# A change to a kernel

A Trainium2 kernel in raw Bass. Each change is traced through the code before it is run; then its result is given, and at the end why.

## The inputs

From the reference program:

~~~python
D_MODEL = 1024
BATCH = 1
SEQ = 256
DEPTH = 1
HEAD_DIM = 64
MIX_WIDTH = D_MODEL
ATT_HEADS = 8
GDN_HEADS = 8
ATT_WIDTH = ATT_HEADS * HEAD_DIM
GDN_WIDTH = GDN_HEADS * HEAD_DIM
MOBA_BLOCK = 256
MOBA_TOPK = 3
MOBA_QCHUNK = 32
GDN_CHUNK = 64
CONV_WIDTH = 4
D_FF = 4 * D_MODEL
REL_BUCKETS = 32
REL_MAX_EXACT = 16
REL_MAX_DIST = 128
EPS = 1e-6
IN_SIZES = [ATT_WIDTH, ATT_WIDTH, ATT_WIDTH, 3 * GDN_WIDTH, GDN_WIDTH, GDN_HEADS, GDN_HEADS]
IN_COLS = sum(IN_SIZES)
CONV_WIDTH_2 = D_MODEL
CONV_K = 3
RET_HEADS = 4
RET_QK_DIM = D_MODEL // RET_HEADS
RET_V_DIM = 2 * RET_QK_DIM
RET_QK = RET_HEADS * RET_QK_DIM
RET_V = RET_HEADS * RET_V_DIM
CHUNK = 128
ROPE_BASE = 10000.0
D_FF_2 = -(-8 * D_MODEL // (3 * 256)) * 256
IN_SIZES_2 = (CONV_WIDTH_2, CONV_WIDTH_2, CONV_WIDTH_2, RET_QK, RET_QK, RET_V, RET_V, D_MODEL, D_MODEL)
N_IN = sum(IN_SIZES_2)
_drawn_inputs = setup_inputs
def setup_inputs(seed=0):
    out = dict(first_inputs(seed))
    for name, value in second_inputs(seed + 1).items():
        if name != "x":
            out[name + "_2"] = value
    return out
def setup_inputs(seed=0):
    import zlib
    import numpy as np
    out = dict(_drawn_inputs(seed))
    spreads = {}
    factors = {'g_ret_2': 6.306, 'g_ffn_2': 3.732}
    for name, (base, spread) in spreads.items():
        noise = np.random.default_rng([zlib.crc32(name.encode()), seed]).standard_normal(out[name].shape)
        drawn = base * np.exp(spread * noise) if base else spread * noise
        out[name] = __import__('jax').numpy.asarray(drawn.astype(out[name].dtype))
    for name, factor in factors.items():
        out[name] = (out[name] * factor).astype(out[name].dtype)
    return out
~~~

## The kernel

This version passes the check below. Parts that the changes do not touch are left out, as marked.

~~~python
import math
from contextlib import ExitStack
import numpy as np
import concourse.bass as bass
from concourse import mybir
F32 = mybir.dt.float32
FR = mybir.dt.float32r
ALU = mybir.AluOpType
ACT = mybir.ActivationFunctionType
AXX = mybir.AxisListType.X
EPS = 1e-6
S = 256
# ... lines 13 to 24 left out
BASE = 8
LEVELS = (8, 16, 32)
def level_mask(s):
# ... lines 28 to 30 left out
    return (low | (i == j)).astype(np.float32)
def table_gdn():
    i = np.arange(128)[:, None]
    j = np.arange(128)[None, :]
    same = i // BASE == j // BASE
# ... lines 36 to 41 stand in the diff
    half[:, 192:256] = np.tile(same[0:64, 0:64], (2, 1))
    half[:, 256:320] = np.tile(np.eye(64), (2, 1))
    parts.append(half)
    return np.ascontiguousarray(np.concatenate(parts, 1))
def table_onehot():
    t = np.zeros((32, 384), np.float32)
# ... lines 48 to 110 left out
class Line:
    def __init__(self, sem):
        self.sem, self.at, self.strict = sem, {}, False
    def begin(self, e):
        self.e, self.n, self.met, self.arrivals = e, 0, {}, {}
    def tick(self, *names):
        self.n += 1
        for name in names:
            self.at[name] = self.n
        return 1
    def mark(self, name):
        self.at[name] = self.n
    def wait_ge(self, by, name):
        value = by.at[name] if self.strict else by.at.get(name, 1)
        if value and self.met.get(by, 0) < value:
            self.met[by] = value
            self.e.wait_ge(by.sem, value)
    def wait_dma(self, sem, value=16):
        if self.arrivals.get(sem, 0) < value:
            self.arrivals[sem] = value
            self.e.wait_ge(sem, value)
# ... lines 132 to 136 left out
def bc(a, n):
    return a.unsqueeze(2).broadcast_to([128, a.shape[1], n])
# ... lines 139 to 142 left out
def heads(a):
    return a.rearrange("p (h n) -> p h n", n=64)
# ... lines 145 to 148 left out
def quarters(a):
    return a.rearrange("p (a s) -> p a s", a=4)
# ... lines 151 to 158 left out
def memory(nc, top):
    M = Memory()
    def sb(stack, name, shape, dt=F32):
        return stack.enter_context(nc.sbuf_tensor("t_" + name, shape, dt))
    M.banks = top.enter_context(nc.psum_tensor("banks", [128, 8, 512], F32))
    M.bank = [M.banks[:, i, :] for i in range(8)]
    M.raw = sb(top, "raw", [128, RR, U])
    M.wh = sb(top, "wh", [128, HR, U], FR)
    M.wl = sb(top, "wl", [128, HR, U], FR)
    M.hx = sb(top, "hx", [128, 8, 2, S], FR)
    M.hh, M.hl = M.hx[:, :, 0, :], M.hx[:, :, 1, :]
    M.x = sb(top, "x", [128, 2, D])
    M.xt = sb(top, "xt", [128, 2, D])
    M.ident = sb(top, "ident", [128, 128])
    M.small = sb(top, "small", [128, 256])
    st = M.st = sb(top, "st", [128, 128])
    M.half = sb(top, "half", [128, 128])
    hold = sb(top, "hold", [128, 2048])
    M.wbc = hold[:, 0:1024]
    M.rest = M.wbc.rearrange("p (i n) -> p i n", i=2)
    M.junk, M.junk2 = hold[:, 1024:1536], hold[:, 1536:2048]
    M.ms, M.mp, M.part, M.xpart = st[:, 0:2], st[:, 2:4], st[:, 4:8], st[:, 8:12]
    M.lg, M.sp = st[:, 16:24], st[:, 24:32]
    M.mv, M.rs = st[:, 40:44].rearrange("p (n w) -> p n w", w=2), st[:, 44:46]
    with ExitStack() as p1:
        cin = M.cin = sb(p1, "cin", [128, 12, S + 3])
        cout = M.cout = sb(p1, "cout", [128, 12, S])
        tm = M.tm = sb(p1, "tm", [128, 2, 1536])
        kb = M.kb = sb(p1, "kb", [128, 2, 512])
        M.dU = sb(p1, "dU", [128, 16, 128])
        M.AT = hold[:].rearrange("p (s n) -> p s n", n=128)
        tab = M.tab = sb(p1, "tab", [128, 10, 128])
        gs = M.gs = sb(p1, "gs", [128, 256])
        M.rbc = sb(p1, "rbc", [128, S])[:]
        cin1 = cin[:].rearrange("p a b -> p (a b)")
        cout1 = cout[:].rearrange("p a s -> p (a s)")
        M.ng8 = kb[:, 0, 0:384]
        M.xT = cout1[:, 0:8 * S]
        M.X = cin1[:, 0:1024].rearrange("p (s n) -> p s n", s=16)
        M.sq = cin1[:, 0:2048]
        M.zz = cin1[:, 2048:3072].rearrange("p (t n) -> p t n", t=2)
        M.nearby = M.xt[:].rearrange("p t (s n) -> p (t s) n", n=128)
        M.XT = M.xt[:, 0, :].rearrange("p (s n) -> p s n", n=64)
# ... lines 202 to 212 stand in the diff
        M.ea, M.beta, M.graw, M.gcum = gs[:, 48:56], gs[:, 56:72], gs[:, 72:88], gs[:, 88:104]
        M.fold = gs[:, 208:224]
        M.eg, M.kdx, M.rn, M.so = gs[:, 104:120], gs[:, 120:136], gs[:, 136:168], gs[:, 176:192]
        M.ab_ = M.ng8[:, 0:128].rearrange("p (s i) -> p s i", i=BASE)
        M.xc = M.ng8[:, 128:256].rearrange("p (s i) -> p s i", i=BASE)
# ... lines 218 to 225 stand in the diff
        with ExitStack() as pa:
            M.qT = sb(pa, "qT", [128, 4, S])
            M.kTa = sb(pa, "kTa", [128, 4, S])
            M.va = sb(pa, "va", [128, 2, 512])
            M.P = sb(pa, "P", [128, 2, 384])
            M.PT = sb(pa, "PT", [128, 2, 384])
# ... lines 232 to 241 stand in the diff
        M.rl = sb(p2, "rl", [128, 2, 512])
        M.sqb = sb(p2, "sqb", [128, 2, 512])
        M.mh = sb(p2, "mh", [128, 6, S], FR)
        M.ml = sb(p2, "ml", [128, 6, S], FR)
    with ExitStack() as p3:
        M.ya = sb(p3, "ya", [128, 2, D])
        M.Dm = sb(p3, "Dm", [128, 4, 512])
# ... lines 249 to 260 left out
        M.gt = sb(p3, "gt", [128, 4, S])
        M.rt = sb(p3, "rt", [128, 2, 512])
        M.ry = sb(p3, "ry", [128, 4, S])
        M.rh = sb(p3, "rh", [128, 4, S], FR)
        M.Dh, M.Dl = (sb(p3, n, [128, 2, 512], FR) for n in ("Dh", "Dl"))
        M.vh, M.vl = (sb(p3, n, [128, 2, 512], FR) for n in ("vh", "vl"))
        M.rlo = sb(p3, "rlo", [128, 4, S], FR)
        M.sg = sb(p3, "sg", [128, 2, 2, 512])
        M.gh = sb(p3, "gh", [128, 8, S], FR)
        M.gl_ = sb(p3, "gl_", [128, 8, S], FR)
        M.bn = sb(p3, "bn", [128, 2, 8])
    with ExitStack() as p4:
        M.gl = sb(p4, "gl", [128, 2, 512])
        M.gsum = sb(p4, "gsum", [128, 2, 512])
        M.usum = sb(p4, "usum", [128, 2, 512])
        M.gtail = sb(p4, "gtail", [128, 2, 512])
        M.utail = sb(p4, "utail", [128, 2, 512])
        M.fh = sb(p4, "fh", [128, 4, S], FR)
        M.fl = sb(p4, "fl", [128, 4, S], FR)
    return M
def build(nc, A, out):
    with ExitStack() as top:
        M = memory(nc, top)
        PE, AC, DV, PO = (Line(top.enter_context(nc.semaphore(n + "_done"))) for n in ("pe", "act", "dve", "pool"))
        raw_in = [top.enter_context(nc.semaphore(f"raw_in{i}")) for i in range(RR)]
        LD = {n: top.enter_context(nc.semaphore("in_" + n)) for n in (
            "x0", "x1", "small", "ident", "tab", "onehot", "neg", "rbT", "scr", "skew", "post_mix", "post_mlp",
            "dist", "rope", "g_final", "pre", "wab", *(f"T{h}" for h in range(8)), *(f"xT{p}" for p in range(4)),
            *(f"W{i}_{p}" for i, n in PIECES.items() for p in range(n - 1)))}
        s_out = top.enter_context(nc.semaphore("out_written"))
        at = {}
        H, W = (M.hh, M.hl), (M.wh, M.wl)
        bank, st, gs, tab, ident = M.bank, M.st, M.gs, M.tab, M.ident
        acc = [[0, 1], [2, 3]]
        TAPS = [("tap", a, 3) for a in range(8)]
# ... lines 296 to 298 left out
        def tensor(e):
# ... lines 300 to 302 left out
            def take(tile, b=None):
                if b is None:
                    b = 4 + turn[0] % 4
                    turn[0] += 1
                at[tile] = b
                return b
            def opened(b):
                if free[b]:
                    q.wait_ge(*free[b])
            def drain(b, by, name):
                free[b] = (by, name)
# ... lines 314 to 317 left out
            def all_of(by, name):
                return lambda k: q.wait_ge(by, name)
            def transpose(o, i):
                q.wait_dma(LD["ident"])
                return e.transpose(o, i, ident[:])
# ... lines 323 to 382 left out
            def a_unit(kind, name, act, arrived, ks, outs, first, last, hooks={}):
# ... lines 384 to 387 left out
                nk, ncb = len(ks), len(outs[0])
# ... lines 389 to 433 left out
            def c_block(name, arrived, drains, mid=None, banks=(None, None)):
# ... lines 435 to 441 left out
            def constants(n):
                q.wait_ge(PO, "half")
                for i in range(n):
                    e.matmul(bank[3][:, 0:128], M.half[:], M.half[:], start=True, stop=True)
# ... lines 446 to 474 left out
            def gates_unit():
                b = take("ab", 1)
                opened(b)
                q.wait_ge(PO, "wab")
# ... lines 479 to 486 left out
            def bias_row():
                b = take("bias", 0)
                opened(b)
                q.wait_dma(LD["onehot"])
                q.wait_dma(LD["rbT"])
                e.matmul(bank[b][0:8, 0:384], M.rb, M.oh, start=True, stop=True).then_inc(q.sem, q.tick("bias"))
                drain(b, DV, "row")
            def roots():
# ... lines 495 to 497 left out
                for t in range(2):
                    q.wait_ge(PO, ("rstd", "in", t))
# ... lines 500 to 503 left out
            def gates():
                b = take("gates")
                opened(b)
                q.wait_ge(AC, "ab")
                q.wait_ge(DV, "fold")
                for c in range(2):
                    m = e.matmul(bank[b][:, c * 16:c * 16 + 16], M.ab[:, c * 128:c * 128 + 128], M.fold, start=True,
# ... lines 511 to 537 stand in the diff
                    b = take("sums")
                    opened(b)
                    q.wait_dma(LD["tab"])
                    q.wait_ge(DV, "graw")
                    e.matmul(bank[b][:, 0:16], M.triu, M.graw, start=True, stop=True)
                    e.matmul(bank[b][:, 16:32], M.ones, M.graw, start=True, stop=True).then_inc(q.sem, q.tick("sums"))
                    drain(b, DV, "kdx0")
                    for g in range(4):
# ... lines 546 to 549 left out
                            m = e.matmul(bank[b][:, i * 128:i * 128 + 128],
                                         M.graw[:, s:s + 1].broadcast_to([128, 128]), M.triu, start=True, stop=True)
                        m.then_inc(q.sem, q.tick(("decay", g)))
# ... lines 553 to 569 stand in the diff
                q.wait_ge(DV, ("qk", 1))
                q.wait_ge(AC, ("qk", 3))
                for b in bs:
                    opened(b)
                for w, b in enumerate(bs):
                    r = slice(64 * w, 64 * w + 64)
                    e.matmul(bank[b][:, 0:128], M.qT[r, p, 0:128], M.kTa[r, p, 0:128], start=True, stop=True)
                for w, b in enumerate(bs):
                    r = slice(64 * w, 64 * w + 64)
                    e.matmul(bank[b][:, 128:384], M.qT[r, p, 128:256], M.kTa[r, p, :], start=True,
                             stop=True).then_inc(q.sem, q.tick(("S", 2 * p + w)))
                    drain(b, DV, ("P", 2 * p + w))
            def att_turn(p):
                for h in (2 * p, 2 * p + 1):
# ... lines 584 to 589 left out
                    drain(b, AC, ("PT", h))
            def att_out(p):
                b = take(("PV", p), 3)
                opened(b)
                q.wait_ge(AC, ("PT", 2 * p + 1))
                q.wait_ge(AC, ("va", 1))
                for i, (o, n) in enumerate((((0, 256), (0, 256)), ((128, 256), (256, 384)))):
                    for h in (2 * p, 2 * p + 1):
                        p0 = 64 * (h % 2)
                        m = e.matmul(bank[b][p0:p0 + 64, o[0]:o[1]], M.va[:, i, h * 64:h * 64 + 64],
                                     M.PTs[h % 4][:, n[0]:n[1]], start=i == 0, stop=i == 1)
                m.then_inc(q.sem, q.tick(("PV", p)))
# ... lines 602 to 608 stand in the diff
                for i in range(2):
# ... lines 610 to 619 stand in the diff
                    drain(b, DV, ("dq", g + w))
            b_unit(("qk", 2), AC, ("qk", 2))
# ... lines 622 to 692 left out
            def cross(c):
# ... lines 694 to 699 left out
                m.then_inc(q.sem, q.tick(("cross", c)))
                drain(b, DV, ("zt", c))
            def mend(c):
                q.wait_ge(DV, ("zt", c))
# ... lines 704 to 710 stand in the diff
            q.wait_ge(PO, ("vb", 1))
            solve(0, M.tm[:, 0, 1024:1536])
            att_out(3)
            cross(0)
            q.mark("attention")
            def after_state():
# ... lines 717 to 723 stand in the diff
                                 M.vn[:, h * 64:h * 64 + 64], start=True, stop=True)
                m.then_inc(q.sem, q.tick("s1"))
                drain(b, AC, "s1")
                b = take("o0")
                opened(b)
                q.wait_ge(DV, ("dq", 7))
# ... lines 730 to 734 left out
                for which in range(2):
                    bs = [take(("onto", which, w)) for w in range(2)]
                    for b in bs:
                        opened(b)
                    q.wait_ge(AC, "s1")
# ... lines 740 to 746 stand in the diff
                    for w, b in enumerate(bs):
                        drain(b, DV, ("onto", which, w))
            def second():
                q.wait_ge(DV, "r1")
                solve(1, M.r1)
# ... lines 752 to 810 left out
            def scores(h):
                b = take(("sc", h), h)
                opened(b)
                q.wait_ge(PO, ("rot", h, 0))
                q.wait_ge(PO, ("rot", h, 1))
# ... lines 816 to 962 left out
        def scalar(e):
# ... lines 964 to 978 left out
            def hi_piece(p, parts):
# ... lines 980 to 987 left out
                e.copy(M.wh[:, i % HR, p * n:p * n + n], M.raw[:, i % RR, p * n:p * n + n]).then_inc(
                    q.sem, q.tick(("hi", i, p), *[("hi", i)] * (p == parts - 1)))
# ... lines 990 to 992 left out
            def square_of(a, o, name):
                q.wait_ge(q, "junk")
                e.activation(M.junk, a, ACT.Square, scale=1.0 / 32, accum_out=o).then_inc(q.sem, q.tick(name, "junk"))
# ... lines 996 to 999 left out
            def norm_half(g, t, c):
                q.wait_ge(DV, ("add", g, t, c))
                square_of(M.x[:, t, cols(c)], M.xpart[:, 2 * t + c:2 * t + c + 1], ("xsq", g, t, c))
            def scale_x(g, t):
                q.wait_ge(PO, ("rstd", g, t))
                e.activation(M.xt[:, t, cols(1)], M.x[:, t, cols(1)], ACT.Copy,
                             scale=M.ms[:, t:t + 1]).then_inc(q.sem, q.tick(("xn", g, t, 1)))
            def leading_of_x(g, t, k, w):
# ... lines 1008 to 1011 left out
                e.activation(M.hh[:, k, t * 128:t * 128 + 128], bank[at["turn", g, t, p]][:, c], ACT.Copy,
                             scale=w[:, k:k + 1]).then_inc(q.sem, q.tick(("xh", g, t, k)))
            def between(g, w, taken, dst):
                def squares(t, c):
                    q.wait_ge(PE, (("mix" if g == "mlp" else "mlp"), t, c))
                    if (t, c) == (1, 1):
                        q.wait_ge(DV, ("m", g, t, c))
                    square_of(bank[2 * t + c][:], M.part[:, 2 * t + c:2 * t + c + 1], ("psq", g, t, c))
# ... lines 1020 to 1032 left out
                for t in range(2):
                    q.wait_ge(PE, ("first", g, t))
                    e.copy(dst[:, t, :], bank[at["first", g, t]][:]).then_inc(q.sem, q.tick(taken(t)))
# ... lines 1036 to 1038 left out
            def leading_of_tokens(*ks):
                for k in ks:
                    q.wait_dma(LD["pre"])
                    q.wait_dma(LD[f"xT{k // 2}"])
                    e.activation(M.hh[:, k, :], M.xT[:, k * S:k * S + S], ACT.Copy,
                                 scale=par("pre_mix")[:, k:k + 1]).then_inc(q.sem, q.tick(("xh", "in", k)))
            e.dma_start(M.small[:, 0:8], A["small"][:, 0:8]).then_inc(LD["pre"], 16)
            q.wait_ge(PO, "half")
            e.activation(M.lg, M.half[:, 0:8], ACT.Copy).then_inc(q.sem, q.tick("table"))
# ... lines 1048 to 1053 left out
            e.copy(M.ab, bank[at["ab"]][:, 0:S]).then_inc(q.sem, q.tick("ab"))
# ... lines 1055 to 1061 left out
            e.copy(M.rbc, bank[at["roots"]][:, 0:S]).then_inc(q.sem, q.tick("rbc"))
            hi_halves()
            cw = par("conv1").rearrange("p (a k) -> p a k", k=4)
            def silu_of(u):
# ... lines 1066 to 1088 stand in the diff
                    e.activation(M.eb1, M.eb1, ACT.Exp, scale=-1.0).then_inc(q.sem, q.tick("eb1"))
                    q.wait_dma(LD["small"])
                    e.activation(M.ea, par("A_log"), ACT.Exp).then_inc(q.sem, q.tick("ea"))
                    q.wait_ge(q, "sn1")
# ... lines 1093 to 1098 stand in the diff
                    a = 2 * u + i
                    e.activation(M.cout[:, a, :], M.cin[:, a, 0:S], ACT.Copy,
                                 scale=cw[:, a, 0:1]).then_inc(q.sem, q.tick(("tap", a, 0)))
# ... lines 1102 to 1107 left out
            def qk(u):
                next_unit()
                q.wait_ge(PE, ("qk", u))
                e.activation(M.qT[:, 2 * (u % 2):2 * (u % 2) + 2, :], halves(bank[at["qk", u]][:]), ACT.Copy,
                             scale=0.125).then_inc(q.sem, q.tick(("qk", u)))
            next_unit()
            next_unit()
            for c in range(2):
# ... lines 1116 to 1118 left out
                q.wait_ge(PO, ("rstd", "in", c))
                e.activation(M.zz[:, c, :], bank[at["z", c]][:], ACT.Silu, scale=M.ms[:, c:c + 1]).then_inc(
                    q.sem, q.tick(("zz", c)))
            q.wait_ge(DV, ("dU", 3))
            e.activation(M.dU[:], M.dU[:], ACT.Exp).then_inc(q.sem, q.tick("dexp"))
            q.wait_ge(DV, "gc")
            e.activation(M.eg, M.gcum, ACT.Exp).then_inc(q.sem, q.tick("eg"))
# ... lines 1126 to 1137 stand in the diff
            def att_exp(h):
                nm, sm = (gs[:, 192 + 4 * (h % 4) + a:194 + 4 * (h % 4) + a] for a in (0, 2))
                q.wait_ge(DV, ("nm", h))
                for i, (lo, hi_) in enumerate(((0, 128), (128, 384))):
                    e.activation(M.Ps[h % 4][:, lo:hi_], M.Ps[h % 4][:, lo:hi_], ACT.Exp, bias=nm[:, i:i + 1],
                                 accum_out=sm[:, i:i + 1]).then_inc(q.sem, q.tick(("exp", h)))
            def att_turn(p):
                for h in (2 * p, 2 * p + 1):
# ... lines 1146 to 1148 left out
                    e.copy(M.PTs[h % 4], bank[at["Pt", h]][:, 0:384]).then_inc(q.sem, q.tick(("PT", h)))
            def att_out(p):
                q.wait_ge(PE, ("PV", p))
                q.wait_ge(PE, "w_in read")
                e.copy(M.hh[:, p, :], bank[3][:, 0:256]).then_inc(q.sem, q.tick(("oh", p)))
            for i in range(2):
                q.wait_ge(PE, ("co", i))
                e.copy(M.co[:, i * 512:i * 512 + 512], bank[i][:]).then_inc(q.sem, q.tick(("co", i)))
# ... lines 1157 to 1159 left out
            for c in range(2):
                q.wait_ge(PE, ("va", c))
                e.activation(M.va[:, c, :], bank[at["va", c]][:], ACT.Copy,
                             scale=M.ms[:, c:c + 1]).then_inc(q.sem, q.tick(("va", c)))
# ... lines 1164 to 1166 left out
            for g in range(2):
                q.wait_ge(PE, ("Xt", g))
                e.copy(M.X[:, 8 * g:8 * g + 8, :], heads(bank[at["Xt", g]][:])).then_inc(q.sem, q.tick(("X", 0, g)))
                att_exp(2 + g)
            att_out(0)
            for l in range(len(LEVELS)):
                if l:
                    for g in range(2):
                        q.wait_ge(PE, ("Xi", l, g))
                        e.copy(M.XT[:, 8 * g:8 * g + 8, :], heads(bank[at["Xi", l, g]][:])).then_inc(
# ... lines 1177 to 1179 left out
                dst = M.XT if l == len(LEVELS) - 1 else M.X
                for g in range(2):
                    q.wait_ge(PE, ("R", l, g))
                    e.copy(dst[:, 8 * g:8 * g + 8, :], heads(bank[at["R", l, g]][:])).then_inc(
# ... lines 1184 to 1190 left out
            def first_half(c):
# ... lines 1192 to 1194 left out
                e.copy(M.vn[0:64, :], bank[at["v", c]][0:64, :]).then_inc(q.sem, q.tick(("y1", c)))
            def second_half(c):
                q.wait_ge(PE, ("vm", c))
                e.copy(M.vn[64:128, :], bank[at["v", c]][64:128, :]).then_inc(q.sem, q.tick(("v", c)))
# ... lines 1199 to 1205 left out
            e.copy(M.S1, bank[at["s1"]][:, 0:256]).then_inc(q.sem, q.tick("s1"))
            def gated_norm(c, name):
                q.wait_ge(DV, name)
                e.activation(M.osq[:, c * 512:c * 512 + 512], M.o_all[:, c, :], ACT.Square,
                             scale=0.125).then_inc(q.sem, q.tick(("osq", c)))
            def turn_y(c):
                q.wait_ge(PE, ("ty", c))
                e.copy(M.hh[:, 4:8, c * 128:c * 128 + 128], quarters(bank[at["ty", c]][:])).then_inc(
# ... lines 1214 to 1403 left out
        def vector(e):
# ... lines 1405 to 1430 left out
            def tt(o, a, b, op, *names):
                return e.tensor_tensor(o, a, b, op).then_inc(q.sem, q.tick(*names))
            def ts(o, a, s1, s2, op0, op1, *names):
                if op1 is None:
                    return e.tensor_scalar(o, a, s1, None, op0).then_inc(q.sem, q.tick(*names))
                return e.tensor_scalar(o, a, s1, s2, op0, op1).then_inc(q.sem, q.tick(*names))
            def stt(o, a, s, b, op0, op1, *names):
                return e.scalar_tensor_tensor(out=o, in0=a, scalar=s, in1=b, op0=op0,
                                              op1=op1).then_inc(q.sem, q.tick(*names))
# ... lines 1440 to 1466 left out
            def post_half(g, t, c):
                q.wait_ge(PO, ("post", g, t))
# ... lines 1469 to 1510 left out
            e.tensor_reduce(M.fold, ident[:].rearrange("p (g j) -> p j g", g=4)[:, 16:32, :], AXX, ALU.add).then_inc(
                q.sem, q.tick("fold"))
            cw = par("conv1").rearrange("p (a k) -> p a k", k=4)
            rq, rk = (M.rn.rearrange("p (c w h) -> p c w h", c=2, w=2)[:, :, w, :] for w in range(2))
# ... lines 1515 to 1517 left out
            for c in range(2):
                q.wait_ge(PO, ("rstd", "in", c))
# ... lines 1520 to 1532 left out
            q.wait_dma(LD["onehot"])
            q.wait_dma(LD["neg"])
            tt(M.rrow, bank[at["bias"]][0:8, 0:384], M.ng, ALU.add, "row")
            for u in range(6):
# ... lines 1537 to 1540 left out
                if u == 0:
# ... lines 1542 to 1544 left out
                    e.reciprocal(M.beta, M.eb1).then_inc(q.sem, q.tick("beta"))
                    q.wait_ge(AC, "sn2")
                    stt(M.sn, M.sa1, 0.0, M.sn, ALU.max, ALU.add, "sn3")
                    q.wait_ge(q, "sn3")
                    q.wait_ge(AC, "ea")
                    stt(M.graw.rearrange("p (c h) -> p c h", c=2), M.sn.rearrange("p (c h) -> p c h", c=2), -1.0,
# ... lines 1551 to 1563 stand in the diff
                        a = 2 * u + i
                        q.wait_ge(AC if k == 1 else q, ("tap", a, k - 1))
                        stt(M.cout[:, a, :], M.cin[:, a, k:k + S], cw[:, a, k:k + 1], M.cout[:, a, :], ALU.mult,
                            ALU.add, ("tap", a, k))
                if u == 3:
                    q.wait_ge(PE, "sums")
# ... lines 1570 to 1572 left out
                    tt(M.kdx, bank[b][:, 16:32], M.gcum, ALU.subtract, "kdx0")
                    for g in range(4):
                        b = at["decay", g]
                        q.wait_ge(PE, ("decay", g))
                        for i in range(4):
# ... lines 1578 to 1598 stand in the diff
            def att_scores(h):
                nm = gs[:, 192 + 4 * (h % 4):194 + 4 * (h % 4)]
                parts = ((0, 128), (128, 384))
                P = M.Ps[h % 4]
# ... lines 1603 to 1605 left out
                q.wait_dma(LD[f"T{h}"], 32)
# ... lines 1607 to 1609 left out
                q.wait_ge(q, ("P", h))
                for i, (l, r) in enumerate(parts):
                    e.tensor_reduce(nm[:, i:i + 1], P[:, l:r], AXX, ALU.max).then_inc(q.sem, q.tick(("nm0", h)))
                q.wait_ge(q, ("nm0", h))
                ts(nm, nm, -1.0, None, ALU.mult, None, ("nm", h))
            def att_norm(h):
                sm = gs[:, 194 + 4 * (h % 4):196 + 4 * (h % 4)]
                q.wait_ge(AC, ("exp", h))
                e.reciprocal(sm, sm).then_inc(q.sem, q.tick(("sm", h)))
# ... lines 1619 to 1621 left out
            def att_out(p):
                q.wait_ge(AC, ("oh", p))
                tt(M.hl[:, p, :], bank[3][:, 0:256], M.hh[:, p, :].bitcast(F32), ALU.subtract, ("ol", p))
            for g in range(8):
                s0 = 8 * (g // 4) + 4 * (g % 4 // 2) + g % 2
# ... lines 1627 to 1635 stand in the diff
            q.wait_ge(q, "near")
            blocks = M.nearby.rearrange("p s (b i) -> p s b i", i=BASE)
            for n in (8, 4, 2):
                tt(blocks[:, :, 0:n, :], blocks[:, :, 0:n, :], blocks[:, :, n:2 * n, :], ALU.add, ("fold", n))
# ... lines 1640 to 1652 left out
            e.tensor_copy(M.xc, rep(M.delta, 16)).then_inc(q.sem, q.tick(("xc0", 0)))
# ... lines 1654 to 1660 left out
            q.wait_ge(q, ("xc0", BASE - 1))
# ... lines 1662 to 1669 left out
            for l in range(len(LEVELS)):
# ... lines 1671 to 1676 left out
                if l < 2:
                    for h in (2 * l + 4, 2 * l + 5):
                        att_scores(h)
                    for h in (2 * l + 4, 2 * l + 5):
# ... lines 1681 to 1687 stand in the diff
            q.mark("attention")
            q.wait_ge(PE, "o0")
            e.tensor_copy(M.o_all[:, 0, :], bank[at["o0"]][:]).then_inc(q.sem, q.tick("oa"))
            eg1 = M.eg[:, 8:16].rearrange("p (j w) -> p j w", w=2)
            for which, dst in enumerate((M.r1, M.qs)):
                for w in range(2):
                    q.wait_ge(PE, ("onto", which, w))
                    tt(heads(dst).rearrange("p (j w) n -> p j w n", w=2)[:, :, w, :],
                       heads(bank[at["onto", which, w]][:, 0:256]), bc(eg1[:, :, w], 64), ALU.mult, ("onto", which, w))
# ... lines 1697 to 1703 stand in the diff
                q.wait_ge(AC, ("osq", c))
# ... lines 1705 to 1711 stand in the diff
                    to_second_half(1)
                q.wait_ge(PO, ("so", c))
                tt(heads(o), heads(o), bc(so, 64), ALU.mult, ("on", c))
                q.wait_ge(q, ("on", c))
                q.wait_ge(PO, ("zw", 1))
# ... lines 1717 to 1785 left out
            for i in range(4):
# ... lines 1787 to 1793 left out
                q.wait_ge(PO, "uc")
# ... lines 1795 to 1961 left out
            for by in (PE, AC, PO):
                q.wait_ge(by, "ffn")
# ... lines 1964 to 1983 left out
            for t in range(2):
                for c in range(2):
# ... lines 1986 to 1989 left out
                    q.wait_ge(q, ("add", "out", t, c))
                    tt(M.xt[:, t, cols(c)], d, M.wbc[:, cols(c)], ALU.mult, ("xg", t, c))
                norm_x("out", t)
                q.wait_ge(PO, ("rstd", "out", t))
# ... lines 1994 to 1996 left out
        def gpsimd(e):
            q = PO
            q.begin(e)
            def tt(o, a, b, op, *names):
                return e.tensor_tensor(o, a, b, op).then_inc(q.sem, q.tick(*names))
            def root(a, name):
                q.wait_ge(q, "half")
# ... lines 2004 to 2007 left out
            def load_T(h):
                skew, dst = A["skew"], M.Ts[h % 4]
                q.wait_dma(LD["skew"])
                if h >= 4:
                    q.wait_ge(DV, ("P", h - 4))
                e.dma_start(dst[:, 128:384], bass.AP(skew.tensor, h * 128 * 384 + 127,
                                                     [[383, 128], [1, 256]])).then_inc(LD[f"T{h}"], 16)
                e.dma_start(dst[:, 0:128], bass.AP(skew.tensor, h * 128 * 384 + 255,
# ... lines 2016 to 2028 stand in the diff
            q.wait_ge(DV, "row")
            e.dma_start(A["scr"], M.rrow).then_inc(LD["scr"], 16)
            q.wait_dma(LD["scr"])
            e.dma_start(A["skew"], bass.AP(A["scr"].tensor, 0, [[384, 8], [0, 128], [1, 384]])).then_inc(LD["skew"], 16)
# ... lines 2033 to 2053 stand in the diff
                q.wait_ge(AC, ("zz", c))
                q.wait_dma(LD["small"])
                tt(z, z, rep(par("gdn_w"), 8), ALU.mult, ("zw", c))
            for by in (PE, AC, DV):
                q.wait_ge(by, "attention")
            e.dma_start(M.wbc, A["post_mix"].partition_broadcast(128)).then_inc(LD["post_mix"], 16)
            for c in range(2):
                q.wait_ge(DV, ("so1", c))
# ... lines 2062 to 2071 left out
            for by in (PE, AC, DV):
                q.wait_ge(by, "mix2")
# ... lines 2074 to 2076 left out
            for h in range(4):
                for w, dst in enumerate((M.qr, M.kr)):
                    va, vb = halves(M.ra[:, w, 0, :]), halves(M.ra[:, w, 1, :])
                    q.wait_ge(DV, ("rb", h, w))
# ... lines 2081 to 2083 left out
            for by in (PE, AC, DV):
                q.wait_ge(by, "conv done")
# ... lines 2086 to 2096 left out
            for by in (PE, AC, DV):
                q.wait_ge(by, "ffn")
# ... lines 2099 to 2148 left out
def kernel(**inputs):
# ... lines 2150 to 2173 left out
    onehot, neg = table_onehot()
# ... lines 2175 to 2184 left out
    A = {n: nc.dram_tensor("in_" + n, a.shape, F32, kind="ExternalInput").ap() for n, a in arrays.items()}
    A["skew"] = nc.dram_tensor("skew", [8, 128, 384], F32, kind="Internal").ap()
    A["scr"] = nc.dram_tensor("scr", [8, 384], F32, kind="Internal").ap()
# ... lines 2188 to 2191 left out
~~~

## The check

Each version is built for the chip and then run in the instruction-level simulator with its race detector on. The run must end, and the outputs must be finite and agree with the reference within bounds. A version can fail by a data race, a semaphore race, a deadlock, NaN or inf, wrong values, a read of memory that it has not written, or a refusal by the build. The simulator fills memory that was never written with NaN and refuses most reads of bytes that still belong to an earlier tile.

## Change 1, to the kernel above

~~~diff
--- before.py
+++ after.py
@@ -36,6 +36,7 @@
     parts = [(i <= j).astype(np.float32), np.where(i == j, 1, NEG).astype(np.float32), np.ones((128, 128), np.float32),
              (same & (i < j)).astype(np.float32), same.astype(np.float32), (i % BASE == j).astype(np.float32),
              np.where(i <= j, 0, NEG).astype(np.float32)]
+    parts[5][:, 64:66] = i // 64 == np.arange(2)
     half = np.zeros((128, 384), np.float32)
     for l, s in enumerate(LEVELS):
         half[:, 64 * l:64 * l + 64] = np.tile(level_mask(s)[0:64, 0:64], (2, 1))
@@ -202,11 +203,9 @@
         fold = tab[:, 7:10, :].rearrange("p a n -> p (a n)")
         M.levels = [fold[:, 64 * l:64 * l + 64] for l in range(len(LEVELS))]
         M.same64, M.eye64 = fold[:, 192:256], fold[:, 256:320]
-        M.kT = cout1[:, 0:1024].rearrange("p (j s) -> p j s", j=4)
-        M.kq = cout1[:, 1024:3072].rearrange("p (j c w n) -> p j c w n", j=4, c=2, w=2)
         M.kd = tm[:, 0, 0:512]
         M.triu, M.unit_or_low, M.ones, M.near, M.same, delta, M.cap = (tab[:, i, :] for i in range(7))
-        M.delta = delta[:, 0:BASE]
+        M.delta, M.ind = delta[:, 0:BASE], delta[:, 64:66]
         M.ab = M.dU[:, 0:2, :].rearrange("p a n -> p (a n)")
         M.sa, M.eb = (gs[:, i:i + 16].rearrange("p (c h) -> p c h", c=2) for i in (0, 16))
         M.sa1, M.eb1, M.sn = gs[:, 0:16], gs[:, 16:32], gs[:, 32:48]
@@ -218,8 +217,9 @@
         M.pr = M.ng8[:, 256:384].rearrange("p (s i) -> p s i", i=BASE)
         M.co = M.sq[:, 1024:2048]
         M.Ug = [heads(kb[:, g, :]) for g in range(2)]
-        M.zt = cout1[:, 0:1024].rearrange("p (c n) -> p c n", c=2)
+        M.zt = tm[:, 0, 512:1024]
         M.vn, M.S1 = tm[:, 1, 0:512], tm[:, 1, 512:768]
+        M.bk, M.nk = gs[:, 224:240], gs[:, 240:256]
         M.o_all = M.sq[:, 0:1024].rearrange("p (c n) -> p c n", c=2)
         M.qs, M.r1 = M.sq[:, 1024:1536], M.sq[:, 1536:2048]
         M.osq = kb[:].rearrange("p c n -> p (c n)")
@@ -232,10 +232,12 @@
             M.T = sb(pa, "T", [128, 2, 384])
             M.oh, M.ng = M.PT[0:32, 0, :], M.PT[0:8, 1, :]
             M.rb, M.rrow = M.va[0:32, 0, 0:8], M.va[0:8, 1, 0:384]
-            def four(own, other):
-                return [own[:, 0, :], own[:, 1, :], other[:, 0:384], other[:, 384:768]]
+            def four(own, third, fourth):
+                return [own[:, 0, :], own[:, 1, :], third, fourth]
             M.wab = M.P[:, 0, 0:256]
-            M.Ps, M.PTs, M.Ts = four(M.P, cin1[:, 1024:1792]), four(M.PT, cout1[:, 0:768]), four(M.T, M.xt[:, 1, :])
+            M.Ps = four(M.P, cin1[:, 1024:1408], cin1[:, 1408:1792])
+            M.PTs = four(M.PT, tm[:, 0, 512:896], tm[:, 1, 512:896])
+            M.Ts = four(M.T, M.xt[:, 1, 0:384], M.xt[:, 1, 384:768])
     with ExitStack() as p2:
         M.up = sb(p2, "up", [128, 2, 512])
         M.tail = sb(p2, "tail", [128, 2, 512])
@@ -511,27 +513,36 @@
                                  stop=True)
                 m.then_inc(q.sem, q.tick("gates"))
                 drain(b, DV, "eb")
-            def token_major(w):
-                for c in range(2):
-                    b = take(("tm", w, c), 2 * w + c if w < 2 else None)
-                    opened(b)
-                    for a in range(4):
-                        q.wait_ge(AC, ("silu", 2 * w + a // 2))
-                        m = transpose(bank[b][:, a * 128:a * 128 + 128], M.cout[:, 4 * w + a, c * 128:c * 128 + 128])
-                    m.then_inc(q.sem, q.tick(("tm", w, c)))
-                    drain(b, AC, ("sq" if w < 2 else "tm", w, c))
+            def token_major(w, c, name, by):
+                b = take(name)
+                opened(b)
+                for a in range(4):
+                    q.wait_ge(AC, ("silu", 2 * w + a // 2))
+                    m = transpose(bank[b][:, a * 128:a * 128 + 128], M.cout[:, 4 * w + a, c * 128:c * 128 + 128])
+                m.then_inc(q.sem, q.tick(name))
+                drain(b, by, name)
             def roots_and_gates():
                 roots()
                 gates()
                 bias_row()
-            def queries_and_keys():
-                token_major(0)
-                token_major(1)
-            constants(8)
+            def sums_of_squares():
+                b = take("rn")
+                opened(b)
+                q.wait_dma(LD["tab"])
+                for i in range(2):
+                    q.wait_ge(AC, ("sq", i))
+                    for c in range(2):
+                        for a in range(4 * i, 4 * i + 4):
+                            o = 16 * c + 2 * a
+                            m = e.matmul(bank[b][:, o:o + 2], M.sq[:, a * S + c * 128:a * S + c * 128 + 128], M.ind,
+                                         start=True, stop=True)
+                m.then_inc(q.sem, q.tick("rn"))
+                drain(b, DV, "rn1")
+            constants(12)
             for u in range(6):
                 at_unit = pieced_unit if u < 4 else b_unit
                 at_unit(("conv", u), DV, ("cin", u),
-                        mid=(None, None, roots_and_gates, None, None, queries_and_keys)[u])
+                        mid=(None, None, roots_and_gates, None, None, sums_of_squares)[u])
                 if u == 0:
                     gates_unit()
                 elif u == 3:
@@ -553,17 +564,9 @@
                         drain(b, DV, ("dU", g))
             c_block("z", x_in, [(AC, ("zz", t)) for t in range(2)])
             b_unit(("qk", 0), DV, ("qk", 0), to=0)
-            token_major(2)
             for c in range(2):
-                for w, (src, name) in enumerate(((M.tm[:, c, 512:1024], ("nk", c)), (M.kb[:, c, :], ("kb", c)),
-                                                 (M.tm[:, c, 0:512], ("nq", c)))):
-                    b = take(("kT", c, w))
-                    opened(b)
-                    q.wait_ge(DV, name)
-                    for a in range(4):
-                        m = transpose(bank[b][:, a * 128:a * 128 + 128], src[:, a * 128:a * 128 + 128])
-                    m.then_inc(q.sem, q.tick(("kT", c, w)))
-                    drain(b, AC, ("kT", c, w))
+                token_major(2, c, ("tm", c), AC)
+            token_major(1, 0, "kd", DV)
             b_unit(("qk", 1), DV, ("qk", 1), to=1)
             def att_scores(p):
                 bs = [take(("S", 2 * p + w)) for w in range(2)]
@@ -602,7 +605,6 @@
                 drain(b, DV, ("ol", p))
             for g in range(0, 8, 2):
                 bs = [take(("KQ", g + w), None if g < 4 else g + w - 4) for w in range(2)]
-                q.wait_ge(AC, ("kT", 1, 2))
                 s0 = 8 * (g // 4) + 4 * (g % 4 // 2)
                 for b in bs:
                     opened(b)
@@ -610,10 +612,9 @@
                     for w, b in enumerate(bs):
                         c, h = (s0 + w + 2 * i) // 8, (s0 + w + 2 * i) % 8
                         p0 = 64 * w
-                        m = e.matmul(bank[b][:, i * 256:i * 256 + 256],
-                                     M.kT[p0:p0 + 64, h // 2, c * 128:c * 128 + 128],
-                                     M.kq[p0:p0 + 64, h // 2, c, :, :].rearrange("p w n -> p (w n)"),
-                                     start=True, stop=True)
+                        t, j = slice(c * 128, c * 128 + 128), h // 2
+                        m = e.matmul(bank[b][:, i * 256:i * 256 + 256], M.cout[p0:p0 + 64, 4 + j, t],
+                                     M.cout[p0:p0 + 64, j:j + 5:4, t], start=True, stop=True)
                         if i == 1:
                             m.then_inc(q.sem, q.tick(("KQ", g + w)))
                 for w, b in enumerate(bs):
@@ -704,7 +705,7 @@
                 b = solved[c]
                 for h in range(8):
                     m = e.matmul(bank[b][64:128, h * 64:h * 64 + 64], M.XT[64:128, 8 * c + h, :],
-                                 M.zt[64:128, c, h * 64:h * 64 + 64], start=False, stop=True, skip_group_check=True)
+                                 M.zt[64:128, h * 64:h * 64 + 64], start=False, stop=True, skip_group_check=True)
                 m.then_inc(q.sem, q.tick(("vm", c)))
                 drain(b, AC, ("v", c))
             q.wait_ge(AC, ("X", len(LEVELS), 1))
@@ -717,7 +718,7 @@
                 b = take("s1")
                 opened(b)
                 q.wait_ge(AC, ("v", 0))
-                q.wait_ge(PO, "kd")
+                q.wait_ge(DV, "kd")
                 for h in range(8):
                     p0 = 64 * (h % 2)
                     m = e.matmul(bank[b][p0:p0 + 64, (h // 2) * 64:(h // 2) * 64 + 64], M.kd[:, h * 64:h * 64 + 64],
@@ -740,7 +741,8 @@
                     for j in range(4):
                         for w, b in enumerate(bs):
                             p0 = 64 * w
-                            m = e.matmul(bank[b][:, j * 64:j * 64 + 64], M.kq[p0:p0 + 64, j, 1, which, :],
+                            m = e.matmul(bank[b][:, j * 64:j * 64 + 64],
+                                         M.cout[p0:p0 + 64, (4 + j, j)[which], 128:256],
                                          M.S1[p0:p0 + 64, j * 64:j * 64 + 64], start=True, stop=True)
                             if j == 3:
                                 m.then_inc(q.sem, q.tick(("onto", which, w)))
@@ -1066,23 +1068,15 @@
                 q.wait_ge(DV, ("tap", 2 * u + 1, 3))
                 o = M.cout[:, 2 * u:2 * u + 2, :]
                 e.activation(o, o, ACT.Silu).then_inc(q.sem, q.tick(("silu", u)))
-            def token_major(w):
-                for c in range(2):
-                    b = at["tm", w, c]
-                    q.wait_ge(PE, ("tm", w, c))
-                    e.copy(M.tm[:, c, w * 512:w * 512 + 512], bank[b][:]).then_inc(q.sem, q.tick(("tm", w, c)))
-                    if w < 2:
-                        for name in TAPS:
-                            q.wait_ge(DV, name)
-                        o = (c * 2 + w) * 512
-                        e.activation(M.sq[:, o:o + 512], bank[b][:], ACT.Square).then_inc(
-                            q.sem, q.tick(("sq", w, c)))
+            def squares(i):
+                for name in TAPS:
+                    q.wait_ge(DV, name)
+                e.activation(M.sq[:, i * 1024:i * 1024 + 1024],
+                             M.cout[:, 4 * i:4 * i + 4, :].rearrange("p a s -> p (a s)"), ACT.Square).then_inc(
+                    q.sem, q.tick(("sq", i)))
             for u in range(6):
                 next_unit()
-                if u == 5:
-                    token_major(0)
-                    token_major(1)
-                elif u == 0:
+                if u == 0:
                     q.wait_ge(DV, "sn0")
                     e.activation(M.sn, M.sn, ACT.Exp).then_inc(q.sem, q.tick("sn1"))
                     q.wait_ge(DV, "eb")
@@ -1093,6 +1087,8 @@
                     e.activation(M.sn, M.sn, ACT.Ln, bias=1.0).then_inc(q.sem, q.tick("sn2"))
                 if u == 4:
                     silu_of(3)
+                    squares(0)
+                    squares(1)
                 q.wait_ge(DV, ("cin", u))
                 q.wait_ge(PO, "pad")
                 for i in range(2):
@@ -1126,12 +1122,9 @@
             q.wait_ge(DV, "kdx0")
             e.activation(M.kdx, M.kdx, ACT.Exp).then_inc(q.sem, q.tick("kdx"))
             next_unit()
-            token_major(2)
             for c in range(2):
-                for w, dst in enumerate((M.kT[:, :, c * 128:c * 128 + 128], M.kq[:, :, c, 0, :], M.kq[:, :, c, 1, :])):
-                    q.wait_ge(PE, ("kT", c, w))
-                    e.activation(dst, quarters(bank[at["kT", c, w]][:]), ACT.Copy,
-                                 scale=-1.0 if w == 1 else 1.0).then_inc(q.sem, q.tick(("kT", c, w)))
+                q.wait_ge(PE, ("tm", c))
+                e.copy(M.tm[:, c, 1024:1536], bank[at["tm", c]][:]).then_inc(q.sem, q.tick(("tm", c)))
             next_unit()
             qk(2)
             qk(3)
@@ -1551,13 +1544,15 @@
                         rep(M.ea, 2), ALU.mult, ALU.mult, "graw")
                 elif u == 5:
                     next_unit()
-                    for c in range(2):
-                        for w in range(2):
-                            q.wait_ge(AC, ("sq", w, c))
-                    e.tensor_reduce(M.rn, heads(M.sq), AXX, ALU.add).then_inc(q.sem, q.tick("rn0"))
-                    q.wait_ge(q, "rn0")
-                    ts(rq, rq, EPS, 64.0, ALU.add, ALU.mult, "rn1")
-                    ts(rk, rk, EPS, None, ALU.add, None, "rn1")
+                    q.wait_ge(PE, "rn")
+                    sums = bank[at["rn"]][:, 0:32].rearrange("p (c w h) -> p c w h", c=2, w=2)
+                    ts(rq, sums[:, :, 0, :], EPS, 64.0 * EPS, ALU.add, ALU.mult, "rn1")
+                    ts(rk, sums[:, :, 1, :], EPS, None, ALU.add, None, "rn1")
+                    q.wait_ge(q, "rn1")
+                    bk = M.bk.rearrange("p (c h) -> p c h", c=2)
+                    e.reciprocal(bk, rk).then_inc(q.sem, q.tick("bk0"))
+                    q.wait_ge(q, "bk0")
+                    tt(M.bk, M.bk, M.beta, ALU.mult, "bk")
                     next_unit()
                 for k in range(1, 4):
                     for i in range(2):
@@ -1578,21 +1573,19 @@
                             s = 4 * g + i
                             stt(M.dU[:, s, :], bank[b][:, i * 128:i * 128 + 128], M.gcum[:, s:s + 1], M.cap,
                                 ALU.subtract, ALU.min, ("dU", g))
-            q.wait_ge(PO, "rk")
-            for c in range(2):
-                q.wait_ge(AC, ("tm", 1, c))
-                tt(heads(M.tm[:, c, 512:1024]), heads(M.tm[:, c, 512:1024]), bc(rk[:, c, :], 64), ALU.mult, ("nk", c))
-                q.wait_ge(q, ("nk", c))
-                tt(heads(M.kb[:, c, :]), heads(M.tm[:, c, 512:1024]), bc(M.beta[:, 8 * c:8 * c + 8], 64), ALU.mult,
-                   ("kb", c))
-            q.wait_ge(PO, "rq")
-            for c in range(2):
-                tt(heads(M.tm[:, c, 0:512]), heads(M.tm[:, c, 0:512]), bc(rq[:, c, :], 64), ALU.mult, ("nq", c))
             next_unit()
             def keys(u):
                 q.wait_ge(PE, ("qk", u))
                 tt(M.kTa[:, 2 * u:2 * u + 2, :], halves(bank[at["qk", u]][:]), rep(M.rbc, 2), ALU.mult, ("qk", u))
             keys(0)
+            q.wait_ge(AC, "dexp")
+            q.wait_ge(q, "bk")
+            tt(M.dU[:], M.dU[:], bc(M.bk, 128), ALU.mult, "db")
+            q.wait_ge(AC, "kdx")
+            tt(M.kdx, M.kdx, M.bk, ALU.mult, "kdx1")
+            q.wait_ge(q, "kdx1")
+            q.wait_ge(PE, "kd")
+            tt(heads(M.kd), heads(bank[at["kd"]][:]), bc(M.kdx[:, 0:8], 64), ALU.mult, "kd")
             next_unit()
             next_unit()
             keys(1)
@@ -1627,9 +1620,9 @@
                 v = bank[at["KQ", g]][:].rearrange("p (i w n) -> p i w n", i=2, w=2)
                 a_, du = M.AT[:, s0:s0 + 3:2, :], M.dU[:, s0:s0 + 3:2, :]
                 q.wait_ge(PE, ("KQ", g))
-                q.wait_ge(AC, "dexp")
-                tt(a_, v[:, :, 0, :], du, ALU.mult, ("AT", g))
-                tt(du, v[:, :, 1, :], du, ALU.mult, ("dq", g))
+                q.wait_ge(q, "db")
+                stt(a_, v[:, :, 1, :], -1.0, du, ALU.mult, ALU.mult, ("AT", g))
+                tt(du, v[:, :, 0, :], du, ALU.mult, ("dq", g))
             next_unit()
             q.wait_ge(q, ("AT", 7))
             tt(M.nearby, M.AT, rep(M.near, 16), ALU.mult, "near")
@@ -1681,7 +1674,7 @@
                         att_norm(h)
             def to_second_half(c):
                 q.wait_ge(PE, ("cross", c))
-                e.tensor_copy(M.zt[64:128, c, :], bank[at["cross", c]][64:128, :]).then_inc(q.sem, q.tick(("zt", c)))
+                e.tensor_copy(M.zt[64:128, :], bank[at["cross", c]][64:128, :]).then_inc(q.sem, q.tick(("zt", c)))
             att_out(3)
             to_second_half(0)
             next_unit()
@@ -1697,7 +1690,7 @@
                 if which == 0:
                     q.wait_ge(q, ("onto", 0, 1))
                     q.wait_ge(PO, ("vb", 1))
-                    tt(M.r1, M.tm[:, 1, 1024:1536], M.r1, ALU.add, "r1")
+                    tt(M.r1, M.tm[:, 1, 1024:1536], M.r1, ALU.subtract, "r1")
             next_unit()
             def gated_norm(c):
                 o, so = M.o_all[:, c, :], M.so[:, c * 8:c * 8 + 8]
@@ -1705,7 +1698,7 @@
                 e.tensor_reduce(so, heads(M.osq[:, c * 512:c * 512 + 512]), AXX, ALU.add).then_inc(
                     q.sem, q.tick(("so0", c)))
                 q.wait_ge(q, ("so0", c))
-                ts(so, so, EPS, None, ALU.add, None, ("so1", c))
+                tt(so, so, rq[:, c, :], ALU.add, ("so1", c))
                 if c:
                     lo_piece(0, 2)
                 else:
@@ -2016,13 +2009,13 @@
                                                    [[383, 128], [1, 128]])).then_inc(LD[f"T{h}"], 16)
             e.memset(M.half[:], -0.5).then_inc(q.sem, q.tick("half"))
             e.memset(M.cin[:, :, 0:3], 0.0).then_inc(q.sem, q.tick("pad"))
-            e.dma_start(M.oh, A["onehot"]).then_inc(LD["onehot"], 16)
-            e.dma_start(M.ng, A["neg"]).then_inc(LD["neg"], 16)
-            e.dma_start(M.rb, A["rbT"]).then_inc(LD["rbT"], 16)
             q.wait_dma(LD["wab"])
             q.wait_dma(LD["pre"])
             o = M.wab.rearrange("p (k j) -> p k j", k=8)
             tt(o, o, bc(par("pre_mix"), 32), ALU.mult, "wab")
+            e.dma_start(M.oh, A["onehot"]).then_inc(LD["onehot"], 16)
+            e.dma_start(M.rb, A["rbT"]).then_inc(LD["rbT"], 16)
+            e.dma_start(M.ng, A["neg"]).then_inc(LD["neg"], 16)
             rstd("in", 0)
             rstd("in", 1)
             e.dma_start(tab[:], A["tab"].rearrange("p (a n) -> p a n", n=128)).then_inc(LD["tab"], 16)
@@ -2033,21 +2026,20 @@
             load_T(0)
             load_T(1)
             q.wait_ge(DV, "rn1")
-            for w, name in ((1, "rk"), (0, "rq")):
-                o = M.rn.rearrange("p (c w h) -> p c w h", c=2, w=2)[:, :, w, :]
-                tt(o, o, M.half[:, 0:16].rearrange("p (c h) -> p c h", c=2), ALU.pow, name)
-            q.wait_ge(AC, ("kT", 1, 2))
-            q.wait_ge(AC, "kdx")
-            tt(heads(M.kd), heads(M.tm[:, 0, 512:1024]), bc(M.kdx[:, 0:8], 64), ALU.mult, "kd")
+            rk = M.rn.rearrange("p (c w h) -> p c w h", c=2, w=2)[:, :, 1, :]
+            nk = M.nk.rearrange("p (c h) -> p c h", c=2)
+            tt(nk, rk, M.half[:, 0:16].rearrange("p (c h) -> p c h", c=2), ALU.pow, "nk0")
+            q.wait_ge(q, "nk0")
+            tt(nk, rk, nk, ALU.mult, "nk")
             q.wait_ge(DV, "ab_")
             for h in range(2, 8):
                 load_T(h)
             q.wait_ge(DV, ("Ug", 1, 1))
             for c in range(2):
                 o = heads(M.tm[:, c, 1024:1536])
-                q.wait_ge(AC, ("tm", 2, c))
-                q.wait_ge(DV, "beta")
-                tt(o, o, bc(M.beta[:, 8 * c:8 * c + 8], 64), ALU.mult, ("vb", c))
+                q.wait_ge(AC, ("tm", c))
+                q.wait_ge(q, "nk")
+                tt(o, o, bc(M.nk[:, 8 * c:8 * c + 8], 64), ALU.mult, ("vb", c))
             q.wait_ge(DV, ("Ug", 2, 1))
             for c in range(2):
                 z = heads(M.zz[:, c, :])
~~~

### Trace

Step 1, the hunks in order.
- Table: `parts[5][:, 64:66]` receives a two-column head indicator.
- Memory: `M.kT` and `M.kq` go. `M.ind` is new. `M.zt` moves to `tm[:, 0, 512:1024]`. `M.bk` and `M.nk` take `gs[:, 224:256]`. `PTs[2]` and `PTs[3]` move into `tm`.
- PE: `token_major` becomes per chunk. `sums_of_squares` is new. The `kT` transposes go. `KQ` and `onto` read `M.cout`. `mend` reads one `zt`. `s1` waits `(DV, "kd")`.
- ACT: `squares(i)` runs at u == 4. The q and k copies and the `kT` copies go.
- DVE: the row sums come from PSUM. `bk`, `db`, `kdx1` and `kd` are added. `AT` and `dq` change, `r1` subtracts, and `so1` adds `rq`.
- Pool: three DMAs move after `wab`. `nk0` and `nk` are added, and `vb` scales by `nk`.

Step 2, table and small slots. `i // 64 == np.arange(2)` has shape [128, 2], which fits columns 64:66, and the delta ones use columns 0 to 7 only. `M.fold` ends at 224, `nm`/`sm` use 192:208, and `gs` is 256 wide, so 224:240 and 240:256 are free. The first reader of `M.ind` waits `LD["tab"]`.

Step 3, algebra. With r the key norm, original u_n = beta_n(v_n - sum). Setting y = u*r/beta gives y_n = r_n v_n - sum k_n.k_p bk_p y_p, with bk = beta/r². `dU[p, n]` has the source p on partitions, so `bc(M.bk, 128)` scales the source. `AT` takes `v[:, :, 1, :]` times -1. The moving slice `j:j+5:4` yields rows j (q) and j+4 (k), so index 1 is k and index 0 is q. `vb` becomes v * rk * rk^-0.5 = v * r. `kd` is k * kdx * bk. `r1` is `vb` minus the product, because the stationary k is now unsigned. `(4 + j, j)[which]` gives k and then q, matching r1 and qs.

Step 4, the query norm. Output is now larger by s, with s² = 64(q²+EPS). The norm needs mean + EPS*s², and `ts(rq, ..., EPS, 64.0 * EPS, ALU.add, ALU.mult)` supplies EPS*s². The sum of squares uses scale 0.125, so it is the mean. Values agree.

Step 5, sums in PSUM. For a = 0, c = 0 the columns are 0:2; a = 4 gives 8:10; a = 7, c = 1 gives 30:32. The view `(c w h)` with w stride 8 fits. Every group has `start=True` and disjoint columns, and nothing accumulates, so cleared bits do no harm.

Step 6, are the squares safe against `cin`? `M.sq` is `cin1[:, 0:2048]`. Rows are 259 wide, so it covers rows 0 to 7, and row 8 starts at 2072. `squares` waits for DVE's `("tap", a, 3)` for a = 0..7, and tap 1 on DVE waits for ACT's tap 0. The old readers of these bytes have finished. Units 4 and 5 write rows 8 to 11, outside.

Step 7, are the squares safe against their own input? ACT at u == 4 runs:
`silu_of(3)`: wait DVE `("tap", 7, 3)`, then `e.activation(o, o, ACT.Silu).then_inc(q.sem, q.tick(("silu", u)))` on `cout[:, 6:8, :]`.
`squares(0)`: DVE tap waits, then a read of `cout[:, 0:4, :]`.
`squares(1)`: the same waits, already met, then a read of `cout[:, 4:8, :]`.
The read of rows 6 and 7 consumes what `silu_of(3)` just wrote. Could the tap waits cover it? DVE finished tap 3 of rows 6 and 7 before that Silu started, so a wait on them says nothing about the Silu's completion. `next_unit()` stands before `silu_of(3)`, so it cannot cover it either. No `q.wait_ge(q, ("silu", 3))` is printed, and the body of `squares` is printed in full.

Step 8, does issue order on ACT suffice? The ACT queue is FIFO, but the Trainium skill's VectorE page warns that a same-engine read after write needs a semaphore, and gives a ScalarE accumulator output read stale by the next op as one case. Issue order is not completion. The kernel also follows this rule: `q.wait_ge(q, "sn1")` stands before the Ln that reads ACT's own Exp, `square_of` waits on its own `"junk"`, and DVE taps wait on themselves. The removed code had no such dependency, since ACT's squares read PSUM banks written by PE and waited on PE. The dependency is therefore new and unordered. `squares(0)` between the two instructions shifts the timing but carries no wait on the Silu. Rows 0 to 5 were written by silu(0) to silu(2); lines left out may hold a self-wait for some of these, but none can cover silu(3).

Step 9, the other readers of `cout`. PE's token-major transposes wait `("silu", 2 * w + a // 2)`. For w = 2 this reaches silu 5; for w = 1, silu 3. `KQ` reads rows 0 to 7 later on PE, after waiting on silu 3 and on ACT's `("sq", 1)`, whose larger ticks cover the earlier Silus. Ordered.

Step 10, `kd`. PE fills the bank, and DVE waits PE `"kd"`, ACT `"kdx"` and its own `"kdx1"`. ACT's `kdx` waits `"kdx0"`, issued earlier by DVE, and `dexp` waits `("dU", 3)`, also earlier. No cycle appears. `db` waits `dexp` and `bk`, and the `AT` step waits `db`.

Step 11, moved buffers. `PTs[2]` shares bytes with `zt`. DVE writes `zt` after `att_out(3)`, which waits ACT `("oh", 3)`, itself after PE `("PV", 3)`. The `zt` for c = 1 waits PE `("cross", 1)`, later in PE's program than `mend(0)`, and matmuls complete in order. `S1` over `PTs[3]` follows PE `"s1"`, also after PV 3. These are safe.

Step 12, Pool. `nk0` waits `"rn1"`, `nk` waits `"nk0"`, and `vb` waits `"nk"`. Each own result is waited on, unlike step 7. The moved onehot, rbT and neg loads keep their semaphores; bytes in `PT` and `va` have no earlier user printed.

Step 13, weighing. The algebra, banks and moved buffers hold. The fault is `squares(1)` reading `cout[:, 6:8, :]` after `silu_of(3)` on the same engine without a wait, present on every schedule. The expected first failure is the race detector reporting that pair, or an earlier Silu against `squares(0)`. The remaining doubt is whether the detector treats ACT's in-order queue as ordering.

Verdict before the run: it fails with a data race (chance of passing: 14 in 100).

### Result

The version failed with a data race.

~~~text
RaceCondition: Single-core race (core 0)
READ(t_cout) without proper synchronization with prior op WRITE(t_cout) which is Activation instruction #41, but this READ is only synchronized with Activation instructions through #40.
Prior Instruction I-595 : ACT Activation out=[dt.float32@t_cout_set:[[3072, 128], [1, 512]]] in=[dt.float32@t_cout_set:[[3072, 128], [1, 512]], 0, 1, 0] func=ActivationFunctionType.Silu  update:S[act_done]++1
Current Instruction I-603 : ACT Activation out=[dt.float32@t_cin_set:[[3108, 128], [1, 1024]]] in=[dt.float32@t_cout_set:[[3072, 128], [1, 1024]], 0, 1, 0] func=ActivationFunctionType.Square  update:S[act_done]++1
~~~

## Trying a fix

Step 7 found the missing wait. I-595, Silu #41, writes `t_cout`; I-603, a 1024-wide Square into `t_cin`, reads it while synchronized only through #40. No offset is printed; #41 is silu 0, making the reader `squares(0)`. `squares` must wait on ACT's own `silu`.

~~~diff
--- before.py
+++ after.py
@@ -1070,4 +1070,5 @@
                 e.activation(o, o, ACT.Silu).then_inc(q.sem, q.tick(("silu", u)))
             def squares(i):
+                q.wait_ge(q, ("silu", 2 * i + 1))
                 for name in TAPS:
                     q.wait_ge(DV, name)
~~~

`squares(0)` now waits for silu 1 and `squares(1)` for silu 3; ACT's ticks rise in program order, so silu 0 and 2 are covered too. Both Silus are issued before the waits, so no cycle forms, and no buffer or tick count changes. The remaining risk is a later fault that the race hid, perhaps in the moved buffers or the rescaled norms, whose values have not yet been compared. The printed waits there look complete, so a pass is likely. Chance of passing: 83 in 100.

The patched version passed the check.

The pass confirms that the self-wait closes the reported race and that no hidden fault followed in this check; the patched version was not run on a chip. The patch cures the fault and keeps the whole change: it adds only the order of each Square after the Silus that it reads. The wait for silu 1 was not tested alone. That silu 0, 1 and 2 are issued before the squares rests on left-out lines.

## Why change 1 failed

The deciding rule behind the message: in the checker a read on ACT after a write on ACT needs a wait that covers the write or an explicit drain, in-order queue or not. Before the change ACT's squares read PSUM `bank[b]`, filled by PE and waited on.

Chip harm is unclear. The Trainium skill's VectorE page measured stale same-engine reads between consecutive DVE operations and for a ScalarE accumulator output used as the next operation's `scale`; here a ScalarE Square reads a tile that a ScalarE Silu wrote. For the DVE operations one intervening DVE operation removed the stale read. Here `squares(0)` lies between silu 3 and `squares(1)`, and no run here shows whether that is enough on ScalarE.

The trace in hindsight. The trace's verdict was right, and by the real cause. Step 7 decided it, and step 8 supplied the rule.

Step 11 rests on left-out lines where it says cross 1 is "later in PE's program than `mend(0)`", since the call of `mend(0)` is not printed.

The first result settles step 13's doubt: the detector does not take ACT's queue as ordering. Step 13 offered silu 3 with `squares(1)`, or an earlier Silu with `squares(0)`; the second is the pair reported. The patched version's pass bears out the step's finding that the algebra, banks and moved buffers hold, as far as this check tests them.

To carry over. When a change makes an engine read what the same engine wrote, look for an explicit drain between the two or a wait that covers that last write: on the engine's own semaphore, or on a step of another engine that itself waited for the write. Waits on the producer of the write's input do not cover it.
